# A change to a kernel

A Trainium2 kernel in Tile. Each change is traced through the code before it is run; then its result is given, and at the end why.

## The inputs

From the reference program:

~~~python
D_MODEL = 2048
BATCH = 1
SEQ = 256
DEPTH = 2
HEAD_DIM = 64
N_Q_HEADS = 16
N_KV_HEADS = 4
Q_PER_KV = N_Q_HEADS // N_KV_HEADS
ATTN_WIDTH = N_Q_HEADS * HEAD_DIM
KV_WIDTH = N_KV_HEADS * HEAD_DIM
WINDOW = 128
BLOCK = 128
ROPE_THETA = 10000.0
SGU_GROUPS = 8
SGU_GROUP_DIM = 128
SGU_WIDTH = SGU_GROUPS * SGU_GROUP_DIM
CHUNK = 128
N_BRANCHES = 2
D_FF = ((-(-8 * D_MODEL // 3) + 255) // 256) * 256
IN_WIDTH = ATTN_WIDTH + 2 * KV_WIDTH + 2 * SGU_WIDTH + N_BRANCHES * D_MODEL
EPS = 1e-6
kernel_name = "hybrid_gated_swa_sgu_block"
_drawn_inputs = setup_inputs
def setup_inputs(seed: int = 0) -> dict:
    key = jax.random.key(seed)
    ks = jax.random.split(key, 17)
    D = D_MODEL
    def nrm(k, shape, scale):
        return jax.random.normal(k, shape, jnp.float32) * scale
    return {
        "x": nrm(ks[0], (BATCH, SEQ, D), 1.0),
        "mix_norm": 1.0 + nrm(ks[1], (DEPTH, D), 0.02),
        "w_in": nrm(ks[2], (DEPTH, D, IN_WIDTH), D ** -0.5),
        "q_norm": 1.0 + nrm(ks[3], (DEPTH, HEAD_DIM), 0.02),
        "k_norm": 1.0 + nrm(ks[4], (DEPTH, HEAD_DIM), 0.02),
        "sinks": nrm(ks[5], (DEPTH, N_Q_HEADS), 0.5),
        "sgu_ln_g": 1.0 + nrm(ks[6], (DEPTH, SGU_WIDTH), 0.02),
        "sgu_ln_b": nrm(ks[7], (DEPTH, SGU_WIDTH), 0.02),
        "w_spatial": nrm(ks[8], (DEPTH, SGU_GROUPS, CHUNK, CHUNK), 0.5 * CHUNK ** -0.5),
        "b_spatial": 1.0 + nrm(ks[9], (DEPTH, SGU_GROUPS, CHUNK), 0.02),
        "w_attn_branch": nrm(ks[10], (DEPTH, ATTN_WIDTH, D), ATTN_WIDTH ** -0.5),
        "w_sgu_branch": nrm(ks[11], (DEPTH, SGU_WIDTH, D), SGU_WIDTH ** -0.5),
        "w_out": nrm(ks[12], (DEPTH, D, D), D ** -0.5),
        "ffn_norm": 1.0 + nrm(ks[13], (DEPTH, D), 0.02),
        "w_gate": nrm(ks[14], (DEPTH, D, D_FF), D ** -0.5),
        "w_up": nrm(ks[15], (DEPTH, D, D_FF), D ** -0.5),
        "w_down": nrm(ks[16], (DEPTH, D_FF, D), D_FF ** -0.5),
    }
def setup_inputs(seed=0):
    import zlib
    import numpy as np
    out = dict(_drawn_inputs(seed))
    spreads = {}
    factors = {'mix_norm': 4.044,
     'q_norm': 8.0,
     'k_norm': 8.0,
     'sinks': 197.044,
     'sgu_ln_g': 24.456,
     'sgu_ln_b': 24.146,
     'b_spatial': 5.525,
     'ffn_norm': 10.292}
    for name, (base, spread) in spreads.items():
        noise = np.random.default_rng([zlib.crc32(name.encode()), seed]).standard_normal(out[name].shape)
        drawn = base * np.exp(spread * noise) if base else spread * noise
        out[name] = __import__('jax').numpy.asarray(drawn.astype(out[name].dtype))
    for name, factor in factors.items():
        out[name] = (out[name] * factor).astype(out[name].dtype)
    return out
~~~

## The kernel

This version passes the check below. Parts that the changes do not touch are left out, as marked.

~~~python
from contextlib import ExitStack
import concourse.bass as bass
import concourse.tile as tile
from concourse import mybir
from concourse.masks import make_identity
from concourse._compat import with_exitstack
F32 = mybir.dt.float32
F32R = mybir.dt.float32r
AF = mybir.ActivationFunctionType
ALU = mybir.AluOpType
AX = mybir.AxisListType
P = 128
NT = 2
S = P * NT
D = 2048
DEPTH = 2
HD = 64
NQ = 16
NKV = 4
QW = NQ * HD
KVW = NKV * HD
G = 8
SW = G * P
FF = 5632
CW = 512
NCH = D // CW
EPS = 1e-6
B = 32
W_LOAD = 7
ROUNDS = ((0, 4), (4, 8), (8, 11))
WINO = 0
WINO_NORM = 5, 6, 8, 9, 10, 11
WINO_IN = 6, 7, 8, 12, 13, 14
WINO_FIRST = 6, 7, 8, 9, 10, 11
WINO_MIX = 6, 7, 9, 10, 11, 13
WINO_HID = 11, 12, 17, 18, 19, 20
WINO_END = 9, 10, 12, 13, 14, 15
W_SPLIT = 4
X_FETCH = 2
HID_TWO = (1, 2, 2), (0, 0, 0), (1, 0, 0), (0, 0, 2), (1, 0, 2), (1, 1, 2),
W_HID = 15
FFN_TWO = (1, 0), (1, 1), (1, 2), (2, 0), (2, 1), (2, 2), (1, 3), (0, 2)
W_TWO = 17
W_SUM = 6
W_FIRST, N_FIRST = 3, 10
N_WARM = 8
K_TURN = 7
Q_TURN = 7
W_TURN = 9
SCORES = (17, 22, 27, 32), (37, 42, 47, 52)
V_GELU, V_STEP = 4, 6
U_GELU, U_MIX, U_TURN = 7, (3, 9), (32, 39)
VALUES = (34, 44), (54, 64)
LOAD_BY = (2, 4, 5, 5)
FIRST_PART = [[(("kv", 0),), (("q", 0),)] + early + [(("v", 0),), (("v", 1),), (("gate", 1), ("u", 0)), (("u", 1), ("gate", 2)),
                                                  (("gate", 3), ("gate", 4))]
              for early in ([(("q", 1),), (("gate", 0),)], [(("q", 1), ("gate", 0))])]
@with_exitstack
def hybrid_trunk(ctx: ExitStack, tc: tile.TileContext, x, mix_norm, w_in, q_norm, k_norm, sinks,
                 sgu_ln_g, sgu_ln_b, w_spatial, b_spatial, w_attn_branch, w_sgu_branch, w_out,
                 ffn_norm, w_gate, w_up, w_down, cosine, sine, out):
    nc = tc.nc
    const = ctx.enter_context(tc.tile_pool(name="const", bufs=1))
    lay = ctx.enter_context(tc.tile_pool(name="lay", bufs=1))
    big = ctx.enter_context(tc.tile_pool(name="big", bufs=31))
    wraw = ctx.enter_context(tc.tile_pool(name="wraw", bufs=5))
    wsp = ctx.enter_context(tc.tile_pool(name="wsp", bufs=4))
    tmp = ctx.enter_context(tc.tile_pool(name="tmp", bufs=4))
    small = ctx.enter_context(tc.tile_pool(name="small", bufs=4))
    ps_acc = ctx.enter_context(tc.tile_pool(name="ps_acc", bufs=4, space=bass.MemoryType.PSUM))
    ps_tr = ctx.enter_context(tc.tile_pool(name="ps_tr", bufs=2, space=bass.MemoryType.PSUM))
    ps_at = ctx.enter_context(tc.tile_pool(name="ps_at", bufs=2, space=bass.MemoryType.PSUM))
    names = [0]
    def nm(s):
        names[0] += 1
        return f"{s}_{names[0]}"
    def slot(shape, dt=F32, name="s"):
        return big.tile(shape, dt, tag="s4", name=nm(name))
    def temp(shape=(P, CW), name="t"):
        return tmp.tile(list(shape), F32, tag="t2", name=nm(name))
    def tiny(n, name, bufs=None):
        return small.tile([P, n], F32, tag=f"{name}{n}", name=nm(name), bufs=bufs)
    def cols_of(w_ap, n):
        return [w_ap[:, j * CW:(j + 1) * CW] for j in range(n)]
    O_KV, O_U, O_V, O_GATE = QW, QW + 2 * KVW, QW + 2 * KVW + SW, QW + 2 * KVW + 2 * SW
    NF = FF // CW
    class Plan:
        def __init__(self, key, head, body):
            self.key, self.head, self.body = key, head, body
            self.left = len(head) + len(body)
            self.paired, self.first = bool(head), False
            self.opened, self.acc, self.calls = set(), {}, None
            for e in head + body:
                e["plan"] = self
            for e in body:
                if e["tag"] == "G":
                    self.last_g = e
    raw_no = [0]
    def load_of(w, h, tag="raw"):
        raw_no[0] += 1
        return raw_no[0], w, h, tag
    def half(w, h, tag):
        ld = load_of(w, h)
        return dict(tag=tag, h=h, loads=[ld], src=ld[0])
    def single(key, w):
        return Plan(key, [], [half(w, h, "X") for h in range(w.shape[0] // (2 * P))])
    def rows_of(raw, w, h):
        if w.shape[0] != QW or not any(w is a for a in by_heads):
            return [(raw, w[2 * h * P:2 * (h + 1) * P, :].rearrange("(k p) n -> p k n", p=P))]
        rows = w.rearrange("(c a k d) n -> c a d k n", c=2, a=2, d=HD)
        k = 2 * (h % 2)
        return [(raw[a * HD:(a + 1) * HD], rows[h // 2, a, :, k:k + 2]) for a in range(2)]
    def pair(key, wa, wb, by_unit=False, last_later=False, two=False):
        head, p3 = [], []
        both = (WINO, WINO + 1) if two else (WINO,)
        for w in both:
            h1, h2 = 2 * w, 2 * w + 1
            l11, l12, l21, l22 = (load_of(m, h, t if w == WINO else "slot")
                                  for m, h, t in ((wa, h1, "k11"), (wb, h1, "k12"), (wa, h2, "k21"), (wb, h2, "k22")))
            k11, k12, k21, k22 = l11[0], l12[0], l21[0], l22[0]
            head.append([dict(tag="P1", loads=[l11, l12], src=k11),
                         dict(tag="P5", loads=[], sums=[(k11, k12, k11)], src=k11),
                         dict(tag="P2", loads=[l21, l22], src=k21),
                         dict(tag="P6", loads=[], sums=[(k11, k22, k11)], src=k11),
                         dict(tag="P7", loads=[], sums=[(k12, k22, k12)], src=k12),
                         dict(tag="P4", loads=[], sums=[(k21, k21, k11)], src=k21)])
            p3.append(dict(tag="P3", loads=[], src=k22))
            for e in head[-1] + p3[-1:]:
                e["unit"], e["done"] = w, w == both[-1]
        head = [e for es in zip(*head) for e in es]
        rest = [h for h in range(wa.shape[0] // (2 * P)) if h // 2 not in both]
        g, u = [half(wa, h, "G") for h in rest], [half(wb, h, "U") for h in rest]
        body = g[:3] + p3 + g[3:] + u
        g[1]["then"] = "open"
        if last_later:
            body = g[:2] + p3 + u[:2] + g[2:] + u[2:]
        if by_unit:
            body = g[:2] + p3 + u[:2]
            g[0]["then"] = g[1].pop("then")
            for i in range(2, len(rest), 2):
                body += g[i:i + 2] + u[i:i + 2]
        return Plan(key, head, body)
    plans, by_heads = [], []
    for l in range(DEPTH):
        wl = w_in[l]
        def of_in(kind, c):
            o = {"kv": O_KV, "q": 0, "v": O_V, "u": O_U, "gate": O_GATE}[kind] + c * CW
            return wl[:, o:o + CW]
        for f in FIRST_PART[l]:
            plans.append((single if len(f) == 1 else pair)(("in", l), *(of_in(*c) for c in f)))
        by_heads += cols_of(w_attn_branch[l], NCH)
        c_ = by_heads[-NCH:]
        plans += [pair(("att", l), c_[0], c_[1])] + [single(("att", l), w) for w in c_[2:]]
        plans[-3].first = True
        c_ = cols_of(w_sgu_branch[l], NCH)
        plans += [pair(("in", l), of_in("gate", 5), of_in("gate", 6)), pair(("sgu", l), c_[0], c_[1]),
                  single(("in", l), of_in("gate", 7)), single(("sgu", l), c_[2]), single(("sgu", l), c_[3])]
        c_ = cols_of(w_out[l], NCH)
        plans += [pair(("mix", l), c_[j], c_[j + 1], last_later=j == 0) for j in range(0, NCH, 2)]
        for r, (f0, f1) in enumerate(ROUNDS):
            for f in range(f0, f1):
                plans.append(pair(("ffn", l), w_gate[l, :, f * CW:(f + 1) * CW], w_up[l, :, f * CW:(f + 1) * CW], f == 0,
                                  two=(r, f - f0) in FFN_TWO))
            c_ = cols_of(w_down[l, f0 * CW:f1 * CW, :], NCH)
            plans += [pair(("hid", l, r), c_[j], c_[j + 1], j == 0, two=(l, r, j) in HID_TWO) for j in range(0, NCH, 2)]
    entries = []
    for p in plans:
        if p.head:
            h, n = p.head, 9 if len(p.head) > 6 else 6 if len(ahead.body) > 5 else 4
            t = [entries.pop() for _ in range(n)][::-1]
            if n == 9:
                order = t[:1] + h[:2] + t[1:3] + h[2:4] + t[3:5] + h[6:8] + h[4:6] + t[5:7] + h[8:10] + t[7:9] + h[10:]
                for i in range(2):
                    h[2 + i]["loads"], h[4 + i]["loads"] = h[4 + i]["loads"], []
            elif n == 6:
                order = [t[0], h[0], t[1], h[1], t[2], t[3], h[3], h[2], t[4], h[4], t[5], h[5]]
            else:
                order = [h[0], t[0], h[1], t[1], h[3], h[2], t[2], h[4], t[3], h[5]]
                if ahead.paired:
                    order = [t[0], h[0], t[1], h[1], t[2], h[3], h[2], h[4], t[3], h[5]]
            if n != 9:
                ahead_of = order[order.index(h[3]) - 1]
                ahead_of["loads"] = ahead_of["loads"] + h[2]["loads"]
                h[2]["loads"] = []
            entries += order
        entries += p.body
        ahead = p
    class Stream:
        def __init__(self):
            self.raws, self.parts = {}, []
            self.asked = self.summed = self.at = 0
        def load(self, upto):
            while self.asked < min(upto, len(entries)):
                for key, w, h, tag in entries[self.asked]["loads"]:
                    raw = (slot([P, 2, CW], name="raw") if tag == "slot" else
                           wraw.tile([P, 2, CW], F32, tag=tag, name=nm("raw"), bufs=None if tag == "raw" else 1))
                    for dst, src in rows_of(raw, w, h):
                        if self.raws:
                            self.loaded = nc.sync.dma_start(dst, src)
                        else:
                            for i in range(2):
                                self.loaded = nc.sync.dma_start(dst[:, i:i + 1], src[:, i:i + 1])
                    self.raws[key] = raw
                self.asked += 1
        def add(self, upto):
            while self.summed < min(upto, len(entries)):
                for d, x, y in entries[self.summed].get("sums", ()):
                    with tc.issue_after(self.last.ins):
                        self.last = nc.vector.tensor_tensor(out=self.raws[d], in0=self.raws[x], in1=self.raws[y],
                                                            op=ALU.subtract)
                self.summed += 1
        def split(self, upto):
            while len(self.parts) < min(upto, len(entries)):
                e = entries[len(self.parts)]
                raw = self.raws[e["src"]]
                hi = wsp.tile([P, 2, CW], F32R, tag="hi", name=nm("whi"))
                lo = wsp.tile([P, 2, CW], F32R, tag="lo", name=nm("wlo"))
                one = len(self.parts) < 2
                for i in ([slice(0, 1), slice(1, 2)] if one else [slice(0, 2)]):
                    if not self.parts and i.start == 0:
                        nc.vector.tensor_copy(hi[:, i, :], raw[:, i, :])
                    else:
                        self.high = nc.scalar.activation(hi[:, i, :], raw[:, i, :], AF.Copy)
                    self.last = nc.vector.tensor_tensor(out=lo[:, i, :], in0=raw[:, i, :], in1=hi[:, i, :].bitcast(F32),
                                            op=ALU.subtract)
                self.parts.append((hi, lo))
        def next(self):
            self.load(self.at + W_LOAD)
            self.split(self.at + (W_FIRST if self.at < N_FIRST else W_SPLIT))
            self.add(self.at + W_SUM)
            self.at += 1
            return self.parts[self.at - 1]
    stream = Stream()
    steps = []
    slot_no = [0]
    def after(n, fn):
        steps.append((slot_no[0] + n, fn))
    def tick():
        slot_no[0] += 1
        due = [s for s in steps if s[0] <= slot_no[0]]
        steps[:] = [s for s in steps if s[0] > slot_no[0]]
        for _, fn in sorted(due, key=lambda s: s[0]):
            with tc.issue_after(stream.last.ins):
                fn()
    def x_rows(dram, c):
        return dram[0, :, c * CW:(c + 1) * CW].rearrange("(t p) n -> p t n", p=P)
    kept_x = ctx.enter_context(tc.tile_pool(name="kept_x", bufs=1, space=bass.MemoryType.DRAM))
    held_x = [kept_x.tile([P, NT, CW], F32, tag=f"x{c}", name=f"held_x{c}") for c in range(NCH)]
    xs = [wraw.tile([P, NT, CW], F32, tag=t, name=nm("x"), bufs=1) for t in ("k11", "k12", "k21", "k22")]
    for c in range(NCH):
        for t in range(NT):
            nc.sync.dma_start(xs[c][:, t, :], x[0, t * P:(t + 1) * P, c * CW:(c + 1) * CW])
        stream.load(LOAD_BY[c])
    first_rows = temp((16, P), "first_rows")
    nc.scalar.dma_start(first_rows, mix_norm[0].rearrange("(k p) -> k p", p=P))
    ident = const.tile([P, P], F32, name="ident")
    make_identity(nc, ident)
    warm = temp((P, P), "warm")
    nc.vector.memset(warm, 0.0)
    table = const.tile([P, 1], F32, name="table")
    nc.scalar.activation(table, warm[:, :1], AF.Copy)
    pw_ = ps_at.tile([P, P], F32, tag="at", name="pwarm")
    for i in range(N_WARM):
        nc.tensor.matmul(pw_, warm, warm, start=True, stop=True)
    pf = ps_at.tile([P, CW], F32, tag="at", name="pf")
    nc.tensor.transpose(pf[:, :16], first_rows, ident[:16, :16])
    first_cols = temp((P, 16), "first_cols")
    nc.vector.tensor_copy(first_cols, pf[:, :16])
    neg_half = const.tile([P, 24], F32, name="neg_half")
    nc.gpsimd.memset(neg_half, -0.5)
    held = const.tile([P, 1], F32, name="held")
    hold = nc.gpsimd.tensor_copy(held, xs[2][:, 1, :1])
    def later(dst, src):
        with tc.issue_after(hold.ins):
            nc.gpsimd.dma_start(dst, src)
    def bcast(dst, row):
        later(dst, row.unsqueeze(0).to_broadcast([P, row.shape[0]]))
    def rsqrt(dst, src, n):
        nc.gpsimd.tensor_tensor(out=dst, in0=src, in1=neg_half[:, :n], op=ALU.pow)
    units_at = {}
    turn_of = [0]
    debt, odd = [0], [False]
    def block(units, h, t):
        k, tt = 2 * (h % 2), slice(t * P, (t + 1) * P)
        return units[h // 2][0][:, k:k + 2, tt], units[h // 2][1][:, k:k + 2, tt]
    def banks(p, which):
        if which not in p.acc:
            other = p.paired and p.key[0] != "in" and which == "a" and not p.first
            if other or p.key[0] == "in":
                odd[0] = other and not odd[0]
            pool, tag = (ps_at, "at") if other and odd[0] else (ps_acc, "acc")
            p.acc[which] = [pool.tile([P, CW], F32, tag=tag, name=nm("acc")) for _ in range(NT)]
        return p.acc[which]
    def add_product(p, ps, u, w, low_first=False):
        (uh, ul), (hi, lo) = u, w
        first = id(ps) not in p.opened
        p.opened.add(id(ps))
        for kk in range(2):
            a, b = uh[:, kk, :], ul[:, kk, :]
            for n, part in enumerate((lo, hi) if low_first else (hi, lo)):
                nc.tensor.matmul(ps, a, part[:, kk, :], start=first and kk + n == 0, stop=False, skip_group_check=True)
            nc.tensor.matmul(ps, b, hi[:, kk, :], start=False, stop=kk == 1, skip_group_check=True)
    def step():
        e = entries[stream.at]
        p, tag = e["plan"], e["tag"]
        units = units_at[p.key]
        w = stream.next()
        if tag in "XGU":
            ps = banks(p, "b" if tag == "U" else "a")
            todo = [(ps[t], block(units, e["h"], t)) for t in range(NT)]
        else:
            which, t, form = {"P1": ("a", 1, (0, 0)), "P2": ("a", 0, (1, 0)), "P6": ("a", 1, 1), "P7": ("a", 1, 2),
                              "P4": ("a", 1, (1, 1)), "P5": ("a", 0, 0), "P3": ("b", 0, 3)}[tag]
            todo = [(banks(p, which)[t], tuple(x[:, form] for x in units[e["unit"]][2:]) if isinstance(form, int)
                     else block(units, 2 * e["unit"] + form[0], form[1]))]
        for ps, u in todo:
            add_product(p, ps, u, w, tag in ("P4", "P7"))
# ... lines 318 to 320 left out
        elif tag == "P5":
            p.kept = slot([P, 2, CW], name="kept")
            nc.scalar.activation(p.kept[:, 1, :], a[0], AF.Copy)
            nc.scalar.activation(a[0], a[1], AF.Copy)
# ... lines 325 to 333 left out
        if p.left == 0 and p.paired:
            p.calls[1](b)
        debt[0] += len(todo)
        if debt[0] >= 2:
            debt[0] -= 2
            if p.left or p.paired:
                tick()
    def run(key):
        p = plans[turn_of[0]]
        turn_of[0] += 1
        assert p.key == key
        return p
    def product(key):
        p = run(key)
        while p.left:
            step()
        return p.acc["a"]
    def product_pair(key, on_a, on_b):
        p = run(key)
        p.calls = (on_a, on_b)
        while p.left:
            step()
    def turn(dst, src, queue):
        box = slot([P, 4, 4, NT, B], name="box")
        iv = src.rearrange("p t (k j c) -> p t k j c", j=4, c=B)
        def blocks(t):
            nc.vector.transpose(box[:, :, :, t, :].rearrange("p j k r -> p k j r"), iv[:, t])
        def gather():
            for j in range(4):
                for i in range(4):
                    q = queue if queue is not None else (nc.sync, nc.gpsimd)[i % 2]
                    q.dma_start(dst[j * B:(j + 1) * B, i], box[i * B:(i + 1) * B, j])
        blocks(0)
        after(1, lambda: (blocks(1), gather()))
    def transposed(units, c, src, cols=None, on_pe=False, wino=None, again=False, queue=nc.gpsimd, late=0):
        uh, ul = units[c] if again else (slot([P, 4, S], F32R, "uh"), slot([P, 4, S], F32R, "ul"))
        def view(ap):
            return ap.rearrange("p k (t i r) -> p (k t) i r", t=NT, r=B)
# ... lines 372 to 385 left out
        if on_pe:
            for b in range(2):
                pt = ps_tr.tile([P, 2, S], F32, tag="tr", name=nm("pt"))
# ... lines 389 to 392 left out
                parts(2 * b, 2, lambda k, step, pt=pt: view(pt[:, k:k + step, :]))
            units[c] = (uh, ul)
            return
        tt = slot([P, 4, 4, NT, B], name="tt")
        turn(tt, src, queue)
        def blocks_of(k0):
            return lambda k, step: tt[:, :, k0 + k:k0 + k + step].rearrange("p i k t r -> p (k t) i r")
        if not wino:
            def done():
                parts(2, 2, blocks_of(2))
                units[c] = (uh, ul)
            after(6 + late, lambda: parts(0, 2, blocks_of(0)))
            after(7 + late, done)
            return
        flat = {}
        def scaled(k0):
            if k0 == 0:
                flat["a"] = slot([P, 4, S], name="flat")
            for k in range(k0, k0 + 2):
                nc.scalar.activation(view(flat["a"][:, k:k + 1, :]), blocks_of(k)(0, 1), AF.Copy,
                                     scale=1.0 if cols is None else cols[:, k:k + 1])
        def split_(h, l, f):
            nc.scalar.activation(h, f, AF.Copy)
            nc.vector.tensor_tensor(out=l, in0=f, in1=h.bitcast(F32), op=ALU.subtract)
        def whole():
            if not again:
                split_(uh, ul, flat["a"])
                units[c] = (uh, ul)
        def sums(n):
            if n == 0:
                flat["s"] = slot([P, 4, 2, P], name="sums")
            ss = flat["s"]
            a11, a12, a21, a22 = (flat["a"][:, 2 * k:2 * k + 2, t * P:(t + 1) * P] for t in range(NT) for k in range(2))
            for o, x0, x1, op in ((0, a21, a22, ALU.add), (1, ss[:, 0], a11, ALU.subtract),
                                  (2, a11, a21, ALU.subtract), (3, a12, ss[:, 1], ALU.subtract))[2 * n:2 * n + 2]:
                nc.vector.tensor_tensor(out=ss[:, o], in0=x0, in1=x1, op=op)
        def finished():
            sh = slot([P, 4, 2, P], F32R, "sh")
            sl = slot([P, 4, 2, P], F32R, "sl")
            split_(sh, sl, flat["s"])
            units[c] = (uh, ul, sh, sl)
        for n, fn in zip(wino, (lambda: scaled(0), lambda: scaled(2), whole,
                                lambda: sums(0), lambda: sums(1), finished)):
            after(n, fn)
    def summed(units, c, at):
        uh, ul = units[c]
        flat = slot([P, 4, S], name="flat")
        nc.vector.tensor_tensor(out=flat, in0=uh.bitcast(F32), in1=ul.bitcast(F32), op=ALU.add)
        ss = slot([P, 4, 2, P], name="sums")
        a11, a12, a21, a22 = (flat[:, 2 * k:2 * k + 2, t * P:(t + 1) * P] for t in range(NT) for k in range(2))
        def sums(n):
            for o, x0, x1, op in ((0, a21, a22, ALU.add), (1, ss[:, 0], a11, ALU.subtract),
                                  (2, a11, a21, ALU.subtract), (3, a12, ss[:, 1], ALU.subtract))[2 * n:2 * n + 2]:
                nc.vector.tensor_tensor(out=ss[:, o], in0=x0, in1=x1, op=op)
        def finished():
            sh = slot([P, 4, 2, P], F32R, "sh")
            sl = slot([P, 4, 2, P], F32R, "sl")
            nc.scalar.activation(sh, ss, AF.Copy)
            nc.vector.tensor_tensor(out=sl, in0=ss, in1=sh.bitcast(F32), op=ALU.subtract)
            units[c] = (uh, ul, sh, sl)
        after(at[0], lambda: sums(0))
        after(at[1], lambda: sums(1))
        after(at[2], finished)
    class Norm:
        def __init__(self, cols, soon=False):
            self.cols, self.soon = cols, soon
            self.ss = [tiny(NCH, f"ss{t}", 2) for t in range(NT)]
            self.units, self.x = [None] * NCH, [None] * NCH
        def squares(self, c):
            for t in range(NT):
                junk = temp(name="junk")
                nc.scalar.activation(junk, self.x[c][:, t, :], AF.Square,
                                     accum_out=self.ss[t][:, c:c + 1])
        def unit(self, c, on_pe=False, again=False, queue=nc.gpsimd, late=0):
            transposed(self.units, c, self.x[c], cols=self.cols[:, 4 * c:4 * c + 4],
                       on_pe=on_pe, again=again, queue=queue, late=late,
                       wino=WINO_FIRST if again else None if c != WINO or on_pe else WINO_IN if self.soon else WINO_NORM)
        def finish(self):
            self.r, self.rh = [], []
            for t in range(NT):
                v = tiny(1, f"var{t}", 2)
                nc.vector.tensor_reduce(out=v, in_=self.ss[t], axis=AX.X, op=ALU.add)
                nc.vector.tensor_scalar(out=v, in0=v, scalar1=1.0 / D, scalar2=EPS, op0=ALU.mult, op1=ALU.add)
                r_ = tiny(1, f"rstd{t}", 2)
                rsqrt(r_, v, 1)
                rh = tiny(1, f"rhalf{t}", 2)
                nc.vector.tensor_scalar(out=rh, in0=r_, scalar1=0.5, scalar2=None, op0=ALU.mult)
                self.r.append(r_)
                self.rh.append(rh)
    norm = Norm(first_cols)
    norm.x = xs
    units_at["in", 0] = norm.units
    norm.unit(0, True)
    stream.split(W_FIRST)
    after(1, lambda: norm.unit(1, True))
    after(3, lambda: norm.unit(2, True))
    after(5, lambda: norm.unit(3, True))
    def squared(c):
        with tc.issue_after(stream.high.ins):
            norm.squares(c)
    for c in range(NCH):
        after(3 + c, lambda c=c: squared(c))
    after(7, lambda: norm.finish())
    after(10, lambda: summed(norm.units, WINO, (1, 2, 4)))
    mask = const.tile([P, P], F32, name="mask")
    nc.gpsimd.memset(mask, 0.0)
    nc.gpsimd.affine_select(mask, mask, pattern=[[-1, P]], base=0, channel_multiplier=1,
                            compare_op=ALU.is_ge, fill=-1e30)
    causal = const.tile([P, P], F32, name="causal")
    nc.gpsimd.memset(causal, 1.0)
    nc.gpsimd.affine_select(causal, causal, pattern=[[1, P]], base=0, channel_multiplier=-1, compare_op=ALU.is_ge, fill=0.0)
    cs = const.tile([P, NT, HD // 2], F32, name="cs")
    sn = const.tile([P, NT, HD // 2], F32, name="sn")
    later(cs, cosine.rearrange("(t p) h -> p t h", p=P))
    later(sn, sine.rearrange("(t p) h -> p t h", p=P))
    NB = DEPTH * D // P
    NV = 2 * NB + DEPTH * G
    vrows = temp((NV, P), "vrows")
    def rows():
        later(vrows[:NB, :], mix_norm.rearrange("l (k p) -> (l k) p", p=P))
        later(vrows[NB:2 * NB, :], ffn_norm.rearrange("l (k p) -> (l k) p", p=P))
        later(vrows[2 * NB:, :], b_spatial.rearrange("l g i -> (l g) i"))
    vcols = const.tile([P, NV], F32, name="vcols")
    def mix_cols(l):
        return vcols[:, l * 16:(l + 1) * 16]
    def ffn_cols(l):
        return vcols[:, NB + l * 16:NB + (l + 1) * 16]
    def columns():
        pv = ps_tr.tile([P, CW], F32, tag="tr", name="pv")
        nc.tensor.transpose(pv[:, :NV], vrows, ident[:NV, :NV])
        nc.vector.tensor_copy(vcols, pv[:, :NV])
    after(11, columns)
    H2 = HD // 2
    class Layer:
        def __init__(self, l):
            self.l = l
            self.wr = [None] * 2
            self.gn = lay.tile([P, 2, HD], F32, tag="gn", name=f"gn{l}")
            bcast(self.gn[:, 0, :], q_norm[l])
            bcast(self.gn[:, 1, :], k_norm[l])
            self.snk = lay.tile([P, NQ], F32, tag="snk", name=f"snk{l}")
            bcast(self.snk, sinks[l])
# ... lines 535 to 549 left out
        def tables(self, i):
# ... lines 551 to 553 left out
            ca = lay.tile([P, NT, 2, H2], F32, tag=f"ca{i}", name=f"ca{l}_{i}")
            sa = lay.tile([P, NT, 2, H2], F32, tag=f"sa{i}", name=f"sa{l}_{i}")
# ... lines 556 to 564 left out
        def signs(self):
            l, gn = self.l, self.gn
            self.nsnk = lay.tile([P, NQ], F32, tag="nsnk", name=f"nsnk{l}")
            nc.vector.tensor_scalar(out=self.nsnk, in0=self.snk, scalar1=-1.0, scalar2=None, op0=ALU.mult)
            nc.vector.tensor_scalar(out=gn[:, 0, :], in0=gn[:, 0, :], scalar1=HD ** -0.5, scalar2=None, op0=ALU.mult)
            self.rope = []
        def spatial(self):
            self.wsT = slot([P, G, P], name="wsT")
            for b in range(2):
                pw = ps_tr.tile([P, 4, P], F32, tag="tr", name=nm("pw"))
                for g in range(4):
                    nc.tensor.transpose(pw[:, g, :], self.wr[b][:, g, :], ident)
                nc.vector.tensor_copy(self.wsT[:, 4 * b:4 * b + 4, :], pw)
    layer = [None] * DEPTH
    def prepare(l):
        layer[l] = pl = Layer(l)
        after(5, lambda: pl.tables(0))
        after(6, lambda: pl.tables(1))
    def fetch_large(pl):
        for n, i in ((13, 2), (17, 3), (21, 0), (25, 1)):
            after(n, lambda i=i: pl.fetch(i))
        after(34, pl.spatial)
    class Attention:
        def __init__(self, pl):
            self.pl = pl
            self.qT = [None] * 2
            self.attT = [None] * 2
            self.pT, self.out = {}, {}
            self.exps = stream.high
        def rotate(self, src, n, rope, outs):
            ca, sa = rope
            v3 = src.rearrange("p t (n d) -> p t n d", d=HD)
            sq = slot([P, NT, n, HD], name="sq")
            rq = tiny(NT * n, "rq")
            def norms():
                nc.scalar.activation(sq.rearrange("p t n d -> p t (n d)"), src, AF.Square)
                ssq = tiny(NT * n, "ssq")
                nc.vector.tensor_reduce(out=ssq, in_=sq.rearrange("p t n d -> p (t n) d"), axis=AX.X, op=ALU.add)
                nc.vector.tensor_scalar(out=ssq, in0=ssq, scalar1=1.0 / HD, scalar2=EPS, op0=ALU.mult, op1=ALU.add)
                rsqrt(rq, ssq, NT * n)
            def scaled():
                nc.vector.tensor_tensor(
                    out=v3, in0=v3, op=ALU.mult,
                    in1=rq.rearrange("p (t n) -> p t n", n=n).unsqueeze(3).to_broadcast([P, NT, n, HD]))
            def swapped():
                for hf in range(2):
                    nc.vector.tensor_tensor(
                        out=sq[:, :, :, hf * H2:(hf + 1) * H2], in0=v3[:, :, :, (1 - hf) * H2:(2 - hf) * H2],
                        in1=sa[:, :, hf, :].unsqueeze(2).to_broadcast([P, NT, n, H2]), op=ALU.mult)
            def straight():
                nc.vector.tensor_tensor(
                    out=v3, in0=v3, op=ALU.mult,
                    in1=ca.rearrange("p t a h -> p t (a h)").unsqueeze(2).to_broadcast([P, NT, n, HD]))
            def joined():
                for o in (outs or [v3]):
                    nc.vector.tensor_tensor(out=o, in0=v3, in1=sq, op=ALU.add)
            for i, step in enumerate((norms, scaled, swapped, straight, joined)):
                after(1 + i, step)
        def keys(self, kv):
            self.kv = kv
            kd = slot([P, NT, NKV, 2, HD], name="kd")
            self.rotate(kv[:, :, :KVW], NKV, self.pl.rope[1], [kd[:, :, :, j, :] for j in range(2)])
            self.kT = slot([P, 4, NKV, NT, B], name="kT")
            after(K_TURN, lambda: turn(self.kT, kd.rearrange("p t n a d -> p t (n a d)"), nc.sync))
            after(K_TURN, lambda: nc.vector.tensor_tensor(out=kv[:, 0, :KVW], in0=kv[:, 1, KVW:], in1=kv[:, 0, KVW:],
                                                          op=ALU.subtract))
        def queries(self, c, q):
            self.rotate(q, NQ // 2, self.pl.rope[0], None)
            self.qT[c] = slot([P, 4, S], name="qT")
            self.attT[c] = None
            after(Q_TURN, lambda: self.turn_queries(c, q))
            if c == 0:
                self.base = slot_no[0]
            gone = slot_no[0] - self.base
            for t in range(NT):
                for i in range(2):
                    after(SCORES[c][2 * t + i] - gone, lambda t=t, g=2 * c + i: self.scores(t, g))
                after(VALUES[c][t] - gone, lambda t=t: self.values(t, c))
        def turn_queries(self, c, q):
            tt = slot([P, 4, 4, NT, B], name="tt")
            def ordered(k):
                nc.scalar.activation(self.qT[c][:, k:k + 2].rearrange("p k (t i r) -> p (k t) i r", t=NT, r=B),
                                     tt[:, :, k:k + 2].rearrange("p i k t r -> p (k t) i r"), AF.Copy)
            turn(tt, q, nc.sync)
            after(5, lambda: ordered(0))
            after(6, lambda: ordered(2))
        def scores(self, t, g):
# ... lines 652 to 655 left out
            for j in range(2):
                pscore = ps_at.tile([P, 2, S], F32, tag="at", name=nm("psc"))
                for i in range(2):
                    pair = 2 * g + i
                    nc.tensor.matmul(pscore[:, i, :nk],
                                     self.qT[pair // 4][j * HD:(j + 1) * HD, pair % 4, t * P:(t + 1) * P],
                                     self.kT[j * HD:(j + 1) * HD, :, g, :t + 1, :].rearrange("p i t r -> p t i r"),
                                     start=True, stop=True)
# ... lines 664 to 672 left out
            nc.vector.scalar_tensor_tensor(out=nm_, in0=mx, scalar=-1.0, in1=nsnk[:, 4 * g:4 * g + 4],
                                           op0=ALU.mult, op1=ALU.min)
            es = tiny(4, "es")
            nc.vector.tensor_tensor(out=es, in0=nm_, in1=snk[:, 4 * g:4 * g + 4], op=ALU.add)
# ... lines 677 to 689 left out
        def weights(self, t, g, pr4):
            if g % 2 == 0:
                self.pT[t, g // 2] = [slot([P, 2, 4, P], name="pT") for _ in range(t + 1)]
            pT = self.pT[t, g // 2]
            pt = ps_tr.tile([P, 4, P], F32, tag="tr", name=nm("ppt"))
            for h in range(4):
                nc.tensor.transpose(pt[:, h, :], pr4[:, h, :], ident)
            nc.scalar.activation(pT[0][:, g % 2], pt, AF.Copy)
            if t == 1:
                nc.vector.tensor_tensor(out=pT[1][:, g % 2], in0=pt, in1=causal.unsqueeze(1).to_broadcast([P, 4, P]),
                                        op=ALU.mult)
        def values(self, t, c):
            if t == 0:
                self.out[c] = slot([P, 4, S], F32R, "uh"), slot([P, 4, S], F32R, "ul")
            units = self.out[c]
            po = ps_at.tile([P, 4, P], F32, tag="at", name=nm("po"))
            pT = self.pT[t, c]
            for k in range(t + 1):
                for a in range(2):
                    v = (1 - k) * KVW + (2 * c + a) * HD
                    nc.tensor.matmul(po[a * HD:(a + 1) * HD], self.kv[:, 0, v:v + HD], pT[k][:, a],
                                     start=k == 0, stop=k == t)
            uh, ul = (x[:, :, t * P:(t + 1) * P] for x in units)
            nc.scalar.activation(uh, po, AF.Copy)
            nc.vector.tensor_tensor(out=ul, in0=po, in1=uh.bitcast(F32), op=ALU.subtract)
            if t == NT - 1:
                self.attT[c] = units
    class Spatial:
        def __init__(self, pl, nrm):
            self.pl, self.nrm = pl, nrm
            self.vt, self.ut, self.sguT = [None] * 2, [None] * 2, [None] * 2
        def half(self, ps, name):
            dst = slot([P, NT, CW], name=name)
            for t in range(NT):
                nc.scalar.activation(dst[:, t, :], ps[t], AF.Copy, scale=self.nrm.r[t])
            return dst
        def gelu(self, both):
            last = self.att.exps
            for dst in both:
                for t in range(NT):
                    with tc.issue_after(last.ins):
                        last = nc.scalar.activation(dst[:, t, :], dst[:, t, :], AF.Gelu_apprx_tanh)
            self.att.exps = last
        def v(self, c, ps):
            self.vt[c] = self.half(ps, "v")
            if c == 0:
                return
            after(V_GELU, lambda: self.gelu(self.vt))
            for i in range(4):
                after(V_GELU + 1 + V_STEP * i, lambda i=i: self.center(i // 2, i % 2))
# ... lines 740 to 752 left out
        def scaled(self, c, t, mv, rv):
            vt = self.vt[c]
            for g in range(4):
                nc.vector.tensor_scalar(out=vt[:, t, g * P:(g + 1) * P], in0=vt[:, t, g * P:(g + 1) * P],
                                        scalar1=mv[:, 2 * g:2 * g + 1], scalar2=rv[:, g:g + 1],
                                        op0=ALU.subtract, op1=ALU.mult)
            after(1, lambda: self.shifted(c, t))
        def shifted(self, c, t):
            vt = self.vt[c]
            sl = slice(c * CW, (c + 1) * CW)
            nc.vector.tensor_tensor(out=vt[:, t, :], in0=vt[:, t, :], in1=self.pl.lng[:, sl], op=ALU.mult)
            nc.vector.tensor_tensor(out=vt[:, t, :], in0=vt[:, t, :], in1=self.pl.lnb[:, sl], op=ALU.add)
        def u(self, c, ps):
            self.ut[c] = self.half(ps, "u")
            if c == 0:
                return
            after(U_GELU, lambda: self.gelu(self.ut))
            for i, ut in enumerate(self.ut):
                for b in range(2):
                    after(U_GELU + U_MIX[i] + 2 * b, lambda i=i, b=b, ut=ut: self.mix(i, b, ut))
                after(U_TURN[i], lambda i=i, ut=ut: transposed(self.sguT, i, ut, queue=nc.sync,
                                                               wino=WINO_FIRST if i == WINO else None))
        def mix(self, c, b, ut):
            pg = ps_at.tile([P, 2, NT, P], F32, tag="at", name=nm("psg"))
# ... lines 777 to 780 left out
            for i in range(2):
# ... lines 782 to 785 left out
                nc.vector.scalar_tensor_tensor(out=u, in0=pg[:, i], scalar=vcols[:, bc:bc + 1], in1=u,
                                               op0=ALU.add, op1=ALU.mult)
    def residual(key, nxt=None, scale=1.0, store=False, first=False):
        xt = {}
        def fetched(j):
            xt[j] = slot([P, NT, CW], name="x")
            nc.gpsimd.dma_start(xt[j], x_rows(x, j) if first else held_x[j])
        def chunk(j, sums):
            if j not in xt:
                part = slot([P, NT, CW], name="part")
                for t in range(NT):
                    nc.scalar.activation(part[:, t, :], sums[t], AF.Copy)
                nc.gpsimd.dma_start(held_x[j], part, accum_op=ALU.add)
                return
            for t in range(NT):
                n = 2 if store and j == NCH - 1 else 1
                w = CW // n
                for i in range(n):
                    sl = slice(i * w, (i + 1) * w)
                    nc.vector.scalar_tensor_tensor(out=xt[j][:, t, sl], in0=sums[t][:, sl], scalar=scale,
                                                   in1=xt[j][:, t, sl], op0=ALU.mult, op1=ALU.add)
                    if store:
                        eng = nc.sync if i == 0 else nc.scalar
                        eng.dma_start(out[0, t * P:(t + 1) * P, j * CW + i * w:j * CW + (i + 1) * w], xt[j][:, t, sl])
            if nxt is not None:
                nxt.x[j] = xt[j]
                after(5, lambda: nc.gpsimd.dma_start(held_x[j], xt[j]))
                last = j == NCH - 1 and not nxt.soon
                after(1 if last else 2, lambda: nxt.unit(j, j > 1 and nxt.soon, queue=None if last or j == 1 and nxt.soon or j == WINO and not nxt.soon else nc.gpsimd,
                                                         late=-2 if last else 0))
                after(3, lambda: nxt.squares(j))
                if j == NCH - 1:
                    after(4, lambda: nxt.finish())
                    if not nxt.soon:
                        after(W_TWO, lambda: summed(nxt.units, WINO + 1, (1, 2, 4)))
        for j in range(0, NCH, 2):
            if j == 0 and (nxt is not None or store):
                for i in range(NCH):
                    after(X_FETCH + i, lambda i=i: fetched(i))
            product_pair(key, lambda sums: chunk(j, sums), lambda sums: chunk(j + 1, sums))
        return nxt
    prepare(0)
    rows()
    for l in range(DEPTH):
        gates = {}
        att, spa = Attention(layer[l]), Spatial(layer[l], norm)
        spa.att = att
        units_at["att", l], units_at["sgu", l] = att.attT, spa.sguT
        fetch_large(layer[l])
        def taken(kind, c):
            def by(ps):
                if kind in ("v", "u"):
                    (spa.v if kind == "v" else spa.u)(c, ps)
                    return
                dst = slot([P, NT, CW], name=kind)
                for t in range(NT):
                    nc.scalar.activation(dst[:, t, :], ps[t], AF.Tanh if kind == "gate" else AF.Copy,
                                         scale=(norm.rh if kind == "gate" else norm.r)[t])
                if kind == "gate":
                    gates[c] = dst
                else:
                    att.keys(dst) if kind == "kv" else att.queries(c, dst)
            return by
        def projected(*chunks):
            if len(chunks) == 2:
                product_pair(("in", l), taken(*chunks[0]), taken(*chunks[1]))
            else:
                taken(*chunks[0])(product(("in", l)))
                tick()
        for chunks in FIRST_PART[l]:
            if chunks == FIRST_PART[l][-1]:
                after(1, lambda: summed(att.attT, WINO, (1, 2, 4)))
            projected(*chunks)
        def gated(j, ps):
            ga = gates[j]
            for t in range(NT):
                nc.vector.scalar_tensor_tensor(out=ga[:, t, :], in0=ga[:, t, :], scalar=1.0, in1=ps[t],
                                               op0=ALU.add, op1=ALU.mult)
        product_pair(("att", l), lambda ps: gated(0, ps), lambda ps: gated(1, ps))
        for j in range(2, NCH):
            gated(j, product(("att", l)))
            tick()
        mT = units_at["mix", l] = [None] * NCH
        nxt = Norm(ffn_cols(l))
        units_at["ffn", l] = nxt.units
        def merged(j, ps):
            ga, gb = gates[j], gates[NCH + j]
            for t in range(NT):
                nc.vector.scalar_tensor_tensor(out=gb[:, t, :], in0=gb[:, t, :], scalar=1.0, in1=ps[t],
                                               op0=ALU.add, op1=ALU.mult)
                nc.vector.tensor_tensor(out=ga[:, t, :], in0=ga[:, t, :], in1=gb[:, t, :], op=ALU.add)
            after(2 + 2 * (j == NCH - 1), lambda j=j, ga=ga: transposed(mT, j, ga, on_pe=j == NCH - 1,
                                                                   wino=WINO_MIX if j == WINO else None,
                                                                   queue=None if j in (1, 2) else nc.gpsimd,
                                                                   late=4 if j == 1 else 0))
        projected(("gate", 5), ("gate", 6))
        product_pair(("sgu", l), lambda ps: merged(0, ps), lambda ps: merged(1, ps))
        projected(("gate", 7))
        for j in range(2, NCH):
            merged(j, product(("sgu", l)))
            tick()
        norm = residual(("mix", l), nxt, scale=0.5, first=l == 0)
        if l + 1 < DEPTH:
            after(28, lambda: prepare(l + 1))
        def hidden(hT, c):
            hid = slot([P, NT, CW], name="hid")
            def on_gate(g):
                for t in range(NT):
                    nc.scalar.activation(hid[:, t, :], g[t], AF.Silu, scale=norm.r[t])
            def on_up(up):
                for t in range(NT):
                    nc.vector.scalar_tensor_tensor(out=hid[:, t, :], in0=up[t], scalar=norm.r[t], in1=hid[:, t, :],
                                                   op0=ALU.mult, op1=ALU.mult)
                pe, soon = c == len(hT) - 1 == 2 and l == DEPTH - 1, c == 3 or c > 0 and len(hT) == 3
                after(3 if pe else 1 if soon else 2,
                      lambda: transposed(hT, c, hid, on_pe=pe, wino=None if c != WINO else WINO_HID if len(hT) == 4 else WINO_END,
                                         queue=None if soon else nc.gpsimd, late=-2 if c == 3 or c == 2 and len(hT) == 3 else 4 if c == 1 and len(hT) == 4 else 2 if c == 2 else 0))
            product_pair(("ffn", l), on_gate, on_up)
            if c == WINO + 1 and any((l, r, j) in HID_TWO for j in (0, 2)):
                after(W_HID if f1 < NF else W_HID - 7, lambda: summed(hT, c, (1, 2, 4)))
        for r, (f0, f1) in enumerate(ROUNDS):
            hT = units_at["hid", l, r] = [None] * (f1 - f0)
# ... lines 908 to 911 left out
            elif l + 1 < DEPTH:
                norm = Norm(mix_cols(l + 1), True)
                units_at["in", l + 1] = norm.units
                residual(("hid", l, r), norm)
            else:
                residual(("hid", l, r), store=True)
_INS = ['x', 'mix_norm', 'w_in', 'q_norm', 'k_norm', 'sinks', 'sgu_ln_g', 'sgu_ln_b', 'w_spatial', 'b_spatial',
        'w_attn_branch', 'w_sgu_branch', 'w_out', 'ffn_norm', 'w_gate', 'w_up', 'w_down']
_OUTS = [((1, S, D), 'float32')]
def kernel(**inputs):
# ... lines 922 to 925 left out
    from concourse.bass_utils import run_bass_kernel_spmd as _run
    nc = _bacc.Bacc("TRN2", target_bir_lowering=False, num_devices=1)
    arrays, args = {}, []
    def give(name, a):
        arrays[f"in_{name}_dram"] = a
        args.append(nc.dram_tensor(f"in_{name}_dram", a.shape, _mybir.dt.from_np(a.dtype), kind="ExternalInput").ap())
# ... lines 932 to 938 left out
    for i, (shape, dtype) in enumerate(_OUTS):
        dt = _mybir.dt.from_np(_np.dtype(dtype))
        args.append(nc.dram_tensor(f"out_{i}_dram", shape, dt, kind="ExternalOutput").ap())
# ... lines 942 to 946 left out
~~~

## The check

Each version is built for the chip and then run in the instruction-level simulator with its race detector on. The run must end, and the outputs must be finite and agree with the reference within bounds. A version can fail by a data race, a semaphore race, a deadlock, NaN or inf, wrong values, a read of memory that it has not written, or a refusal by the build. The simulator fills memory that was never written with NaN and refuses most reads of bytes that still belong to an earlier tile. Tile gives a tile its slot at its first write; tiles of one tag take their slots in the order in which the code first writes them, while other ready work may be reordered; a deadlock over slots is found when the kernel is built. The race detector takes semaphore waits and drains, with what follows from them, as order. Queue order serves between TensorE's matmuls and transposes, except in the row-tile case below; on another engine it does not order a compute instruction's write after an earlier compute instruction's read, whatever the distance. It also counts as data races, when nothing orders them, two engines on one PSUM bank and 32-partition quadrant, reads included; two matmuls from different row tiles of one tiling mode into one bank and quadrant; and two Pool instructions in which different Q7 cores both read or both write the same 16 partitions, the cores being counted from each operand's start partition. A wait on an engine's compute instruction covers its earlier compute instructions. Most reads of SBUF or PSUM bytes last written under another tensor's name are refused, padding included.

## Change 1, to the kernel above

~~~diff
--- before.py
+++ after.py
@@ -43,6 +43,8 @@
 W_TWO = 17
 W_SUM = 6
 W_FIRST, N_FIRST = 3, 10
+IN_TWO = ((("gate", 3), ("gate", 4)),)
+AWAY, BACK = (0, 1, 2), 4
 N_WARM = 8
 K_TURN = 7
 Q_TURN = 7
@@ -147,7 +149,10 @@
             o = {"kv": O_KV, "q": 0, "v": O_V, "u": O_U, "gate": O_GATE}[kind] + c * CW
             return wl[:, o:o + CW]
         for f in FIRST_PART[l]:
-            plans.append((single if len(f) == 1 else pair)(("in", l), *(of_in(*c) for c in f)))
+            if len(f) == 1:
+                plans.append(single(("in", l), of_in(*f[0])))
+            else:
+                plans.append(pair(("in", l), *(of_in(*c) for c in f), two=f in IN_TWO))
         by_heads += cols_of(w_attn_branch[l], NCH)
         c_ = by_heads[-NCH:]
         plans += [pair(("att", l), c_[0], c_[1])] + [single(("att", l), w) for w in c_[2:]]
@@ -166,10 +171,11 @@
     entries = []
     for p in plans:
         if p.head:
-            h, n = p.head, 9 if len(p.head) > 6 else 6 if len(ahead.body) > 5 else 4
+            h, n = p.head, min(9, len(ahead.body)) if len(p.head) > 6 else 6 if len(ahead.body) > 5 else 4
             t = [entries.pop() for _ in range(n)][::-1]
-            if n == 9:
-                order = t[:1] + h[:2] + t[1:3] + h[2:4] + t[3:5] + h[6:8] + h[4:6] + t[5:7] + h[8:10] + t[7:9] + h[10:]
+            if n > 7:
+                order = t[:n - 8] + h[:2] + t[n - 8:n - 6] + h[2:4] + t[n - 6:n - 4] + h[6:8] + h[4:6]
+                order += t[n - 4:n - 2] + h[8:10] + t[n - 2:] + h[10:]
                 for i in range(2):
                     h[2 + i]["loads"], h[4 + i]["loads"] = h[4 + i]["loads"], []
             elif n == 6:
@@ -178,7 +184,7 @@
                 order = [h[0], t[0], h[1], t[1], h[3], h[2], t[2], h[4], t[3], h[5]]
                 if ahead.paired:
                     order = [t[0], h[0], t[1], h[1], t[2], h[3], h[2], h[4], t[3], h[5]]
-            if n != 9:
+            if n < 8:
                 ahead_of = order[order.index(h[3]) - 1]
                 ahead_of["loads"] = ahead_of["loads"] + h[2]["loads"]
                 h[2]["loads"] = []
@@ -245,6 +251,7 @@
     def x_rows(dram, c):
         return dram[0, :, c * CW:(c + 1) * CW].rearrange("(t p) n -> p t n", p=P)
     kept_x = ctx.enter_context(tc.tile_pool(name="kept_x", bufs=1, space=bass.MemoryType.DRAM))
+    away = [kept_x.tile([P, NT, CW], F32, tag=f"g{c}", name=f"away{c}") for c in AWAY]
     held_x = [kept_x.tile([P, NT, CW], F32, tag=f"x{c}", name=f"held_x{c}") for c in range(NCH)]
     xs = [wraw.tile([P, NT, CW], F32, tag=t, name=nm("x"), bufs=1) for t in ("k11", "k12", "k21", "k22")]
     for c in range(NCH):
@@ -843,9 +850,15 @@
                                          scale=(norm.rh if kind == "gate" else norm.r)[t])
                 if kind == "gate":
                     gates[c] = dst
+                    if c in AWAY:
+                        after(1, lambda: nc.gpsimd.dma_start(away[c], dst))
+                        gates[c] = None
                 else:
                     att.keys(dst) if kind == "kv" else att.queries(c, dst)
             return by
+        def back(c):
+            gates[c] = slot([P, NT, CW], name="gate")
+            nc.gpsimd.dma_start(gates[c], away[c])
         def projected(*chunks):
             if len(chunks) == 2:
                 product_pair(("in", l), taken(*chunks[0]), taken(*chunks[1]))
@@ -855,6 +868,10 @@
         for chunks in FIRST_PART[l]:
             if chunks == FIRST_PART[l][-1]:
                 after(1, lambda: summed(att.attT, WINO, (1, 2, 4)))
+                for c in AWAY:
+                    after(BACK + c, lambda c=c: back(c))
+            if chunks == (("v", 0),):
+                after(1, lambda: summed(norm.units, WINO + 1, (1, 2, 4)))
             projected(*chunks)
         def gated(j, ps):
             ga = gates[j]
~~~

### Trace

1. Hunks in order.
   - Constants `IN_TWO` and `AWAY, BACK = (0, 1, 2), 4`.
   - The plan of `(gate 3, gate 4)` gets `two=True`: unit 1 also runs in the seven-product form, with four more raws of tag "s4".
   - `n` becomes `min(9, len(ahead.body))` for long heads; the slices are written with `n - 8`.
   - The load-moving branch tests `n < 8`.
   - Three DRAM tiles `away` (tags g0..g2) join pool `kept_x`.
   - Gates 0..2 are stored one tick after they are made, and `gates[c]` is set to None.
   - `back(c)` takes a new slot and loads from `away[c]`.
   - `back` is scheduled at the last first-part pair, and `summed(norm.units, WINO + 1, ...)` at `v 0`.

2. Does the slice rewrite alter existing plans? With n=9, `t[:n-8]=t[:1]`, `t[n-8:n-6]=t[1:3]`, `t[n-6:n-4]=t[3:5]`, `t[n-4:n-2]=t[5:7]`, `t[n-2:]=t[7:9]`: the same order. Body lengths ahead of long heads are 13 (one unit of eight halves), 10 (two units), and 9 for `("hid", 1, 2)` with six halves (4+1+4). All stay at 9. The n=8 arm is not reached.

3. The new plan. Its `ahead` is `(u 1, gate 2)`, body 13, so n=9 and t = g3 g4 g5 u0..u5. The order is g3, P1a, P1b, g4, g5, P5a, P5b, u0, u1, P6a, P6b, P2a, P2b, u2, u3, P7, P7, u4, u5, P4, P4. The P5 entries carry the loads of k21 and k22, ahead of P6, which needs k22. The new body is g0 g1 g2 P3 P3 g3 u0..u3, ten entries; the `att` head after it takes n=6, so t = P3b, g3, u0..u3, and its loads of the single-buffer tags stand after P3a in entry order. P3a's split needs only earlier loads, so that wait ends.

4. Who writes the forms for unit 1? `units[e["unit"]][2:]` needs a four-tuple. In layer 0 `norm.unit(1, True)` sets `(uh, ul)` long before; in layer 1 `done` does. `summed` unpacks two values, which fits both. It fires in the first tick of `v 0`, and `finished` four ticks later. `v 0` and `v 1` give about 16 ticks, and a pair and more follow before P5b. After `v 0`, `norm` is next rebound at `residual(("mix", l), ...)`. The forms exist in time.

5. The round trip of the gates. `c` and `dst` are bound in `taken` and `by`, so the store lambda keeps the right tile though `gates[c] = None` follows. For gate 2, the call comes at the end of its pair, at tick s; the `tick()` of the same step stores it at s+1. The pair of gates 3 and 4 then schedules `back(2)` at s+1+6. The store is traced before the load and both name `away[2]`, so Tile adds the wait for landing. The Trainium skill's DMA page says two DMAs on one queue are not ordered and that the completion semaphore must be awaited; here the tile dependency supplies that wait. Layer 1's store over layer 0's read is the same tile and is tracked.

6. Does `back` run before `gated(0, ...)`? From the start of that run: two P4s (1 tick), body 4·2+4·2+2 = 18 products (9 ticks), and most of the `att` head. That exceeds 6 ticks, and `att`'s callbacks run only after its own `run`. `gates[0]` is a tile by then. Operands are legal: GpSimd DMA between SBUF and DRAM, fp32 both sides.

7. PSUM: `banks` for key "in" always uses `ps_acc`, four buffers. At P1a, old "a" holds two and old "b" can hold two (opened by g[1] and P3; the exact lines are left out). P1a writes new `a[1]` while g4 and g5 still have to finish old "a". In trace order that is five banks of four. Is it a cycle? Earlier, with n=6, t was u0..u5, all after "a" was drained, so this is new. The FFN pairs avoid it through `ps_at`.

8. Following it: P1a waits for old "a" to be released, which needs g4, g5 and `half`'s copies of `u 1`. The matmuls of g4 and g5 write tiles that already have slots, so they are other ready work and may be placed ahead of P1a. Do they have weights? At P1a's step `split` goes to at+4, namely P1a, P1b, g4, g5: exactly four `hi` and four `lo`, free once g3 is done. Their raws were loaded earlier. So g4 and g5 can run, `half` copies, and "a" is released.

9. Could `half`'s slot hang on P1a? At P1b's step the split of P5a is traced; its `hi` waits for P1a's release, and ticks after it are queued on the vector engine behind `stream.last`. A cycle would need an "s4" tile first written by VectorE in such a tick before `half` allocates. By ticks from `q 0` in layer 0: u 0 is taken near 50, P1a/P1b near 57, u 1 near 58. Scores end at 52, `values(0, 1)` is at 54, and the center/scale steps near 55 write into `vt`. No printed "s4" first write falls there; `kept` comes at P5, later. Lines of `scores` and `center` are left out, so this closes only on what is printed.

10. "s4" slots, 31. Near tick 56: units 8 + forms 4, kv 1, pT 2, attention outputs 4, wsT 1, v 2, u 1, raws 4: about 27 on what is printed. Later u 1 and `kept` add 2, before kv and pT go at 64. Near 73: 12 + 4 + 2 + 1 + 4 + up to 4 raws + the first `back`: about 28. At the pair's end: 10 + 6 + 1 + 4 + 5 gates = 26, equal to the former count. The stores free part of what the raws and forms take; the margin is small, and the left-out tiles cannot be counted.

11. Loads for k11/k12 of unit 1 enter "s4" near tick 52, with qT, kT and the last pT still live: 12+3+3+2+1+2+1+2+`kept` 1, about 27. From `q 0`, layer 1's schedule runs about three ticks earlier.

12. Values: the products, sums and in-place subtractions are those of the FFN pairs with the same K=2048, and P3 reads k22, which no sum overwrites. Gates pass through DRAM unchanged.

13. Weighing: no data hazard or missing write is found. The riskiest new access is the first write of the new "a" bank at P1a with `ps_acc` full; the four-deep `hi`/`lo` lookahead lets g4 and g5 go first, which closes it under readiness scheduling. A deadlock there or over "s4" is the remaining danger. The forecast is a pass.

Verdict before the run: it passes the check (chance of passing: 62 in 100).

### Result

The version deadlocked.

~~~text
DeadlockException: Deadlock detected!
Tile raw_504_2543 (needed by I-2544, InstDMACopy from kernel.py::205) is waiting for a slot of tag 'k12' of pool 'wraw' (bufs=1); all of that tag's slots are held by raw_407_2064.
Tile raw_503_2540 (needed by I-2541, InstDMACopy from kernel.py::205) is waiting for a slot of tag 'k11' of pool 'wraw' (bufs=1); all of that tag's slots are held by raw_406_2062.
Tile raw_522_2629 (needed by I-2630, InstDMACopy from kernel.py::205) is waiting for a slot of tag 'k21' of pool 'wraw' (bufs=1); all of that tag's slots are held by raw_433_2175.
Tile raw_523_2632 (needed by I-2633, InstDMACopy from kernel.py::205) is waiting for a slot of tag 'k22' of pool 'wraw' (bufs=1); all of that tag's slots are held by raw_434_2177.
Tile acc_448_2228 (needed by I-2229, InstMatmult from kernel.py::308) is waiting for a slot of tag 'acc' of pool 'ps_acc' (bufs=4); all of that tag's slots are held by acc_358_1830, acc_359_1831, acc_425_2144, acc_426_2145.
Tile whi_450_2237 (needed by I-2239, InstActivation from kernel.py::229) is waiting for a slot of tag 'hi' of pool 'wsp' (bufs=4); all of that tag's slots are held by whi_428_2152, whi_435_2179, whi_439_2193, whi_445_2222.
Tile raw_480_2405 (needed by I-2406, InstDMACopy from kernel.py::205) is waiting for a slot of tag 'raw' of pool 'wraw' (bufs=5); all of that tag's slots are held by raw_444_2220, raw_449_2235, raw_466_2327, raw_470_2352, raw_477_2392.
If the tiles on a line above must be live at the same time, raise bufs= for their tag or give some of them another tag.
  line 959, in kernel: with _tile.TileContext(nc, schedule_with_timeline_sim=True) as tc, tc.manual_schedule(engines={_mybir.EngineType.PE}):
~~~

## Why change 1 failed

Another version passed the same check. Against the failing version:

~~~diff
--- before.py
+++ after.py
@@ -43,8 +43,8 @@
 W_TWO = 17
 W_SUM = 6
 W_FIRST, N_FIRST = 3, 10
-IN_TWO = ((("gate", 3), ("gate", 4)),)
-AWAY, BACK = (0, 1, 2), 4
+IN_TWO = ()
+AWAY, BACK = (0,1,2),4
 N_WARM = 8
 K_TURN = 7
 Q_TURN = 7
@@ -870,7 +870,7 @@
                 after(1, lambda: summed(att.attT, WINO, (1, 2, 4)))
                 for c in AWAY:
                     after(BACK + c, lambda c=c: back(c))
-            if chunks == (("v", 0),):
+            if False:
                 after(1, lambda: summed(norm.units, WINO + 1, (1, 2, 4)))
             projected(*chunks)
         def gated(j, ps):
~~~

The rule comes from the message: `tc.manual_schedule(engines={_mybir.EngineType.PE})` by its name keeps TensorE in code order, which the stall bears out, and tag "acc" has four slots.

`IN_TWO` gives the plan `(gate 3, gate 4)` a twelve-entry head, so `n` becomes 9 after `(u 1, gate 2)`. `t[:n - 8] + h[:2] + t[n - 8:n - 6]` then orders g3, P1a, P1b, g4, g5. By then the old pair has both its "a" and "b" banks open, since g1, whose `"then"` is `"open"`, precedes g3. These are likely acc_358, acc_359 and acc_425, acc_426.

P1 is `("a", 1, (0, 0))` and the key is "in", so `banks` asks `ps_acc` for a fifth live bank. P1a writes the second of the two new tiles, acc_448. The old "a" is released only after g4 and g5, and those matmuls stand behind P1a on TensorE.

The four held "hi" tiles are likely those of P1a, P1b, g4 and g5, with whi_450 that of P5a. The raw lines follow from the stall.

Hunk 1 (`IN_TWO = ()`) restores `n = 6`, where `t` is u0 to u5. The old "a" is then drained before P1. That removes the cycle by giving up the second unit for this pair. The `AWAY` round trip stays and passes.

On a chip. The build stops while the instructions are being ordered, so no program exists and nothing reaches a chip.

The trace in hindsight. Step 7 counted "five banks of four" correctly. Step 8 then dismissed it: g4 and g5 "are other ready work and may be placed ahead of P1a". The check says in general that other ready work may be reordered, but no line printed before the run shows that this holds for TensorE, and the message's `manual_schedule` line speaks against it; ready weights do not free a bank. Step 13 rested the pass on it. Before the run, `(ps_at, "at") if other and odd[0]` was the warning: the FFN pairs, of which the two-unit ones also have P1 among g products, alternate "a" between two pools, while `p.key[0] != "in"` bars this pair from that.

Step 3 listed the next head correctly but checked only its loads. With t = P3b, g3, u0 to u3, the `att` head's P1 follows P3b and precedes g3. `first` keeps that pair in `ps_acc` as well, so five banks would be needed again (not run). The passing version has neither order.

The "s4" concern of steps 9 to 11 is not reported; no line of the message names that tag.

To carry over. When a change interleaves one accumulation group's first matmul into an earlier group's remaining ones, count the open PSUM tiles of the tag at that matmul in code order. Do not let later matmuls overtake it unless a line shows that TensorE's order is free.
